# Conditioned hybrid block: convolution, stick-breaking attention, state-space mixers, gated FFN

A Trainium2 kernel in Tile, and a series of changes to it. Each change is traced through the code, then its result is given.

The kernel normalizes and modulates 512 tokens, then runs a short convolution, stick-breaking attention and a state-space scan, merges them through sigmoid gates and projections, and ends with a gated FFN. Most weights arrive in `chunks`, each group of a chunk loaded into one of three `wraw` slots; `split_piece` cuts weight chunks into high and low parts for `mm3`, while "mod" chunks go straight to `mod_acc`. `attention`, `ssd` and `mods_in_turn` are generators in `sides`, which `pump()` advances one yield at a time between main matmul groups. Results collect in eight PSUM `bank` slots and are read out by VectorE and ScalarE. Tile derives the semaphores; slots of a tag go to tiles in the order in which the code first writes them.

## The inputs

The reference program's inputs, by name, type and shape:

~~~text
x: float32 [1, 512, 1024]
c: float32 [1, 1024]
mod_w: float32 [1, 1024, 6144]
mod_b: float32 [1, 6144]
g_pre_mix: float32 [1, 1024]
g_post_mix: float32 [1, 1024]
g_pre_ffn: float32 [1, 1024]
g_post_ffn: float32 [1, 1024]
w_in: float32 [1, 1024, 5896]
sc_conv_w: float32 [1, 3, 256]
ssm_conv_w: float32 [1, 4, 768]
ssm_conv_b: float32 [1, 768]
ssm_dt_bias: float32 [1, 8]
ssm_a_log: float32 [1, 8]
ssm_d: float32 [1, 8]
ssm_norm_w: float32 [1, 512]
w_sc_out: float32 [1, 256, 1024]
w_sb_out: float32 [1, 256, 1024]
w_ssm_out: float32 [1, 512, 1024]
w_o: float32 [1, 1024, 1024]
w_ffn_in: float32 [1, 1024, 5632]
w_ffn_out: float32 [1, 2816, 1024]
~~~

## The kernel

This version passes the check below.

~~~python
from contextlib import ExitStack
import concourse.bass as bass
import concourse.tile as tile
from concourse import mybir
from concourse._compat import with_exitstack
F32 = mybir.dt.float32
FR = mybir.dt.float32r
AF = mybir.ActivationFunctionType
ALU = mybir.AluOpType
PSUM = bass.MemoryType.PSUM
P = 128
T = 512
NTB = T // P
D = 1024
KD = D // P
FFN = 2816
MF = FFN // P
EPS = 1e-6
NT2 = 39
LOOK = 3
LATE = 3
DBG = None
C_SCB, C_SCC, C_SCX = 0, 256, 512
C_Q, C_K, C_V = 768, 1024, 1280
C_Z, C_XBC, C_DT = 1536, 2048, 2816
C_GATE = (2824, 3848, 4872)
@with_exitstack
def hybrid_block(ctx: ExitStack, tc, x, c, mod_w, mod_b, g_pre_mix, g_post_mix, g_pre_ffn,
                 g_post_ffn, w_in, sc_conv_w, ssm_conv_w, ssm_conv_b, ssm_dt_bias, ssm_a_log,
                 ssm_d, ssm_norm_w, w_sc_out, w_sb_out, w_ssm_out, w_o, w_ffn_in, w_ffn_out,
                 out):
    nc = tc.nc
    vec, act, pool, pe = nc.vector, nc.scalar, nc.gpsimd, nc.tensor
    x, out = x[0], out[0]
    mod_w, mod_b, w_in = mod_w[0], mod_b[0], w_in[0]
    w_o, w_ffn_in, w_ffn_out = w_o[0], w_ffn_in[0], w_ffn_out[0]
    w_sc_out, w_sb_out, w_ssm_out = w_sc_out[0], w_sb_out[0], w_ssm_out[0]
    cp = ctx.enter_context(tc.tile_pool(name="cp", bufs=1))
    wp = ctx.enter_context(tc.tile_pool(name="wp", bufs=4))
    sm = ctx.enter_context(tc.tile_pool(name="sm", bufs=2))
    gp = ctx.enter_context(tc.tile_pool(name="gp", bufs=1))
    ps = ctx.enter_context(tc.tile_pool(name="ps", bufs=8, space=PSUM))
    def bank(name):
        return ps.tile([P, 512], F32, tag="bank", name=name)
    def dbg(name, ap):
        if DBG is not None:
            DBG(nc, name, ap)
    def half(hf):
        return slice(hf * 512, hf * 512 + 512)
    def blk(tb):
        return slice(tb * P, (tb + 1) * P)
    act.preload_act_table_set("natural_log_exp_and_others")
    hh = gp.tile([P, KD, T], FR, tag="h_hi", name="hh")
    hl = gp.tile([P, KD, T], FR, tag="h_lo", name="hl")
    ma = ExitStack()
    tp = ma.enter_context(tc.tile_pool(name="tp", bufs=1))
    def t2(name, dt=F32):
        return tp.tile([P, 512], dt, tag="t2", name=name, bufs=NT2)
    c8 = cp.tile([P, KD], F32, name="c8")
    nc.scalar.dma_start(c8, c[0].rearrange("(p r) -> p r", r=KD))
    def raw_tile():
        return wp.tile([P, 2048], F32, tag="wraw", name="wraw", bufs=3)
    def load_start(k):
        mwt = raw_tile().rearrange("p (r j n) -> p r j n", r=KD, j=2)
        for j in range(2):
            nc.sync.dma_start(
                mwt[:, :, j, :],
                mod_w[:, j * D + k * P:j * D + (k + 1) * P].rearrange("(p r) n -> p r n", r=KD))
        return mwt
    mws = {0: load_start(0)}
    NX = 5
    XM = (4, 5, 0, 1, 2)
    def load_wx(k):
        wr = tp.tile([P, NX * P], F32, tag="wxr", name="wxr", bufs=2)
        nc.sync.dma_start(wr[:, 0:2 * P], w_in[blk(k), C_XBC + 512:C_XBC + 768])
        nc.sync.dma_start(wr[:, 2 * P:], w_in[blk(k), C_XBC:C_XBC + (NX - 2) * P])
        return wr
    wrs = {}
    xn = [[t2("xn") for _ in range(2)] for _ in range(NTB)]
    for tb in range(NTB):
        if tb == NTB - 1:
            wrs[0] = load_wx(0)
        for hf in range(2):
            nc.sync.dma_start(xn[tb][hf], x[blk(tb), half(hf)])
    rows = cp.tile([P, P], F32, name="rows")
    R_GMIX, R_MODB, R_SC, R_SSM, R_CB, R_NW = 0, 8, 32, 38, 62, 68
    early = ((R_GMIX, g_pre_mix), (R_MODB, mod_b[0:2 * D].unsqueeze(0)))
    late = ((R_SC, sc_conv_w[0]), (R_SSM, ssm_conv_w[0]), (R_CB, ssm_conv_b),
            (R_NW, ssm_norm_w))
    def load_rows(eng, parts):
        for r0, src in parts:
            s2 = src.rearrange("a (r q) -> (a r) q", q=P)
            r0 = r0 + 32 if r0 >= 32 else r0
            eng.dma_start(rows[r0:r0 + s2.shape[0], :], s2)
    load_rows(nc.scalar, early)
    eps_c = cp.tile([P, 1], F32, name="eps_c")
    pool.memset(eps_c, EPS)
    one_c = cp.tile([P, 1], F32, name="one_c")
    pool.memset(one_c, 1.0)
    ident = cp.tile([P, P], F32, name="ident")
    pool.memset(ident, 0.0)
    pool.affine_select(out=ident, in_=ident, compare_op=ALU.not_equal, fill=1.0, base=0,
                       pattern=[[-1, P]], channel_multiplier=1)
    ones = cp.tile([P, P], F32, name="ones")
    pool.memset(ones, 1.0)
    onesr = cp.tile([P, P], FR, name="onesr")
    pool.memset(onesr.bitcast(F32), 1.0)
    load_rows(nc.gpsimd, late)
    dtb = cp.tile([P, 8], F32, name="dtb")
    nc.gpsimd.dma_start(dtb, ssm_dt_bias[0].partition_broadcast(P))
    aneg = cp.tile([P, 8], F32, name="aneg")
    nc.gpsimd.dma_start(aneg, ssm_a_log[0].partition_broadcast(P))
    dsk = cp.tile([P, 8], F32, name="dsk")
    nc.gpsimd.dma_start(dsk, ssm_d[0].partition_broadcast(P))
    sc8 = cp.tile([P, KD], F32, name="sc8")
    act.activation(sc8, c8, AF.Exp, scale=-1.0)
    vec.tensor_scalar(sc8, sc8, 1.0, None, op0=ALU.add)
    vec.reciprocal(sc8, sc8)
    vec.tensor_tensor(sc8, sc8, c8, ALU.mult)
    def rstd_from(dst, ssum, n):
        act.activation(dst, ssum, AF.Ln, scale=1.0 / n, bias=eps_c)
        act.activation(dst, dst, AF.Exp, scale=-0.5)
    def split(hi, lo, src):
        act.copy(hi, src)
        vec.tensor_tensor(lo, src, hi.bitcast(F32), ALU.subtract)
    def mm3(o, whi, wlo, xhi, xlo, start, stop):
        pe.matmul(o, whi, xhi, start=start, stop=False)
        pe.matmul(o, whi, xlo, start=False, stop=False)
        pe.matmul(o, wlo, xhi, start=False, stop=stop)
    def sigm(dst, src):
        act.activation(dst, src, AF.Exp, scale=-1.0)
        act.activation(dst, dst, AF.Ln, bias=one_c)
        act.activation(dst, dst, AF.Exp, scale=-1.0)
    chunks, pieces, raws = [], [], []
    at = {"dma": 0, "split": 0, "use": 0, "raw": 0}
    def w_cols(src, c0, n=256):
        chunks.append(("cols", [[(0, KD, src[:, c0:c0 + n])]], n, n // P))
    def w_rows(src, k0, nk, fs, ncol):
        chunks.append(("rows", [[(0, nk, src[k0 * P:(k0 + nk) * P, fs])]], ncol,
                       nk * ncol // 1024))
    def load_chunk():
        kind, groups, ncol, npc = chunks[at["dma"]]
        at["dma"] += 1
        got = []
        for parts in groups:
            raw = raw_tile()[:, 0:KD * 256 if kind != "cols" else KD * ncol]
            raw = raw.rearrange("p (k n) -> p k n", n=ncol)
            for k0, nk, src in parts:
                pat = "(p k) n -> p k n" if kind == "mod" else "(k p) n -> p k n"
                nc.sync.dma_start(raw[:, k0:k0 + nk, :], src.rearrange(pat, k=nk))
            got.append(raw)
        if kind == "mod":
            raws.append(got[0])
        for j in range(npc):
            for raw in got:
                pieces.append((kind, raw, ncol, j))
    def split_piece():
        while at["split"] >= len(pieces):
            load_chunk()
        kind, raw, ncol, j = pieces[at["split"]]
        n = {"cols": P, "v": 264, "rows": ncol}[kind]
        nk = {"cols": KD, "v": 2, "rows": 1024 // n}[kind]
        hi = wp.tile([P, 1024], FR, tag="whi", name="whi")[:, 0:nk * n]
        lo = wp.tile([P, 1024], FR, tag="wlo", name="wlo")[:, 0:nk * n]
        hi = hi.rearrange("p (k n) -> p k n", n=n)
        lo = lo.rearrange("p (k n) -> p k n", n=n)
        ks = slice(j * nk, (j + 1) * nk)
        if kind == "cols":
            split(hi, lo, raw[:, :, blk(j)])
        else:
            split(hi[:, :, 0:ncol], lo[:, :, 0:ncol], raw[:, ks, :])
        if kind == "v":
            split(hi[:, :, 256:264], lo[:, :, 256:264], wdr[:, ks, :])
        pieces[at["split"]] = (hi, lo)
        at["split"] += 1
    def piece():
        i = at["use"]
        at["use"] += 1
        while at["split"] < min(i + LOOK, n_pieces):
            split_piece()
        return pieces[i]
    def mod_chunk():
        i = at["raw"]
        at["raw"] += 1
        while len(raws) <= i:
            load_chunk()
        return raws[i]
    def mod_acc(acc, mw):
        vec.tensor_scalar(acc, mw[:, 0], sc8[:, 0:1], None, op0=ALU.mult)
        for r in range(1, KD):
            vec.scalar_tensor_tensor(acc, mw[:, r], sc8[:, r:r + 1], acc, op0=ALU.mult,
                                     op1=ALU.add)
    pv = bank("pv")
    pe.transpose(pv[:, 0:24], rows[0:24, :], ident[0:24, 0:24])
    V = cp.tile([P, 72], F32, name="V")
    vec.tensor_copy(V[:, 0:24], pv[:, 0:24])
    b1p = cp.tile([P, KD], F32, name="b1p")
    vec.tensor_scalar(b1p, V[:, R_MODB + 8:R_MODB + 16], 1.0, None, op0=ALU.add)
    def start_mod(k):
        mwt = mws.pop(k)
        acc = t2("smacc").rearrange("p (a n) -> p a n", a=2)
        mw2 = mwt.rearrange("p r j n -> p r (j n)")
        for r in range(KD):
            if r < 2:
                vec.tensor_scalar(acc[:, r, :], mw2[:, r], sc8[:, r:r + 1], None, op0=ALU.mult)
            else:
                vec.scalar_tensor_tensor(acc[:, r % 2, :], mw2[:, r], sc8[:, r:r + 1],
                                         acc[:, r % 2, :], op0=ALU.mult, op1=ALU.add)
        out_ = sm.tile([P, 256], F32, tag="macc", name="macc")
        vec.tensor_tensor(out_, acc[:, 0, :], acc[:, 1, :], ALU.add)
        return out_
    def start_w(k):
        wr = wrs.pop(k)
        wh = wp.tile([P, NX * P], FR, tag="whi", name="wxh")
        wl = wp.tile([P, NX * P], FR, tag="wlo", name="wxl")
        act.copy(wh, wr)
        pool.tensor_tensor(wl, wr, wh.bitcast(F32), ALU.subtract)
        return wh, wl
    accs = {0: start_mod(0)}
    ss = sm.tile([P, NTB, 2], F32, name="ss1", bufs=1)
    rs = sm.tile([P, NTB], F32, name="rs1", bufs=1)
    ws = {}
    for tb in range(NTB):
        if tb == NTB - 1:
            ws[0] = start_w(0)
        for hf in range(2):
            sq = t2("sqx")
            if hf == 0 or tb < NTB - 1:
                act.activation(sq, xn[tb][hf], AF.Square, accum_out=ss[:, tb, hf:hf + 1])
            else:
                vec.scalar_tensor_tensor(sq, xn[tb][hf], 1.0, xn[tb][hf], op0=ALU.mult,
                                         op1=ALU.mult, accum_out=ss[:, tb, hf:hf + 1])
        vec.tensor_tensor(rs[:, tb:tb + 1], ss[:, tb, 0:1], ss[:, tb, 1:2], ALU.add)
        rstd_from(rs[:, tb:tb + 1], rs[:, tb:tb + 1], D)
        vec.tensor_scalar(xn[tb][0], xn[tb][0], rs[:, tb:tb + 1], None, op0=ALU.mult)
    px = {m: bank(f"xbc{m}") for m in XM}
    def start_h(k):
        pm = bank("pm")
        for j in range(2):
            pe.matmul(pm[:, j:j + 1], accs[k][:, blk(j)], ones[:, 0:1], start=True, stop=True)
        col = sm.tile([P, 2], F32, tag="mcol", name="mcol")
        vec.tensor_scalar(col[:, 0:1], pm[:, 0:1], V[:, R_MODB + k:R_MODB + k + 1], None,
                          op0=ALU.add)
        vec.tensor_scalar(col[:, 1:2], pm[:, 1:2], b1p[:, k:k + 1],
                          V[:, R_GMIX + k:R_GMIX + k + 1], op0=ALU.add, op1=ALU.mult)
        pt = bank("pt")
        for tb in range(NTB):
            pe.transpose(pt[:, blk(tb)], xn[tb][k // 4][:, blk(k % 4)], ident)
        h32 = t2("h32")
        act.activation(hh[:, k, :], pt, AF.Identity, scale=col[:, 1:2], bias=col[:, 0:1])
        act.activation(h32, pt, AF.Identity, scale=col[:, 1:2], bias=col[:, 0:1])
        vec.tensor_tensor(hl[:, k, :], h32, hh[:, k, :].bitcast(F32), ALU.subtract)
    start_h(0)
    mws[1] = load_start(1)
    accs[1] = start_mod(1)
    for k in range(KD):
        if k + 1 < KD:
            wrs[k + 1] = load_wx(k + 1)
            ws[k + 1] = start_w(k + 1)
        if k + 2 < KD:
            mws[k + 2] = load_start(k + 2)
        wh, wl = ws.pop(k)
        for i in range(NX):
            mm3(px[XM[i]], wh[:, blk(i)], wl[:, blk(i)], hh[:, k, :], hl[:, k, :], k == 0,
                k == KD - 1)
            if i == 1 and k + 1 < KD:
                if k == 2:
                    for tb in range(NTB):
                        vec.tensor_scalar(xn[tb][1], xn[tb][1], rs[:, tb:tb + 1], None,
                                          op0=ALU.mult)
                start_h(k + 1)
                if k + 2 < KD:
                    accs[k + 2] = start_mod(k + 2)
    dbg("hh", hh.bitcast(F32))
    pv = bank("pv2")
    pe.transpose(pv[:, 32:72], rows[64:104, :], ident[64:104, 64:104])
    vec.tensor_copy(V[:, 32:72], pv[:, 32:72])
    ut = tp.tile([P, P], F32, name="ut")
    pool.affine_select(out=ut, in_=ones, compare_op=ALU.is_ge, fill=0.0, base=0,
                       pattern=[[1, P]], channel_multiplier=-1)
    negones = tp.tile([P, P], FR, name="negones")
    pool.memset(negones.bitcast(F32), -1.0)
    tmpt = t2("tmpt")
    pool.affine_select(out=tmpt[:, 0:P], in_=negones.bitcast(F32), compare_op=ALU.is_ge, fill=0.0,
                       base=0, pattern=[[-1, P]], channel_multiplier=1)
    negtri = tp.tile([P, P], FR, name="negtri")
    vec.tensor_copy(negtri, tmpt[:, 0:P])
    sel = tp.tile([40, 8, P], FR, name="sel")
    for q in range(2):
        s_ = t2("sel32")
        s4 = s_[0:40].rearrange("p (h t) -> p h t", h=4)
        pool.memset(s4, 0.0)
        for b in (0, -32):
            pool.affine_select(out=s4, in_=s4, compare_op=ALU.not_equal, fill=1.0,
                               base=b - 4 * q, pattern=[[-1, 4], [0, P]], channel_multiplier=1)
        vec.tensor_copy(sel[:, 4 * q:4 * q + 4, :], s4)
    act.activation(aneg, aneg, AF.Exp)
    vec.tensor_scalar(aneg, aneg, -1.0, None, op0=ALU.mult)
    dcol = cp.tile([P, 4], F32, name="dcol")
    d2 = dsk.rearrange("p (m e) -> p m e", e=2)
    vec.tensor_copy(dcol[0:64, :], d2[0:64, :, 0])
    vec.tensor_copy(dcol[64:128, :], d2[64:128, :, 1])
    x16 = gp.tile([P, 8, T], F32, tag="x16", name="xs")
    xs = [x16[:, m, :] for m in range(6)]
    vt = [x16[:, 6 + m, :] for m in range(2)]
    def ssm_conv(m, src):
        xp = tp.tile([P, T + 3], F32, tag="xp", name="xp", bufs=2)
        pool.memset(xp[:, 0:3], 0.0)
        act.copy(xp[:, 3:], src)
        cv = t2("cv")
        def wcol(k):
            return V[:, R_SSM + 6 * k + m:R_SSM + 6 * k + m + 1]
        vec.tensor_scalar(cv, xp[:, 3:], wcol(3), V[:, R_CB + m:R_CB + m + 1], op0=ALU.mult,
                          op1=ALU.add)
        for k in (2, 1, 0):
            vec.scalar_tensor_tensor(cv, xp[:, k:k + T], wcol(k), cv, op0=ALU.mult, op1=ALU.add)
        sigm(xs[m], cv)
        pool.tensor_tensor(xs[m], cv, xs[m], ALU.mult)
        dbg(f"xs{m}", xs[m])
    for m in XM:
        ssm_conv(m, px[m])
    def cm_tile(pt, w):
        for k in range(KD):
            mm3(pt, w[0][:, k, :], w[1][:, k, :], hh[:, k, :], hl[:, k, :], k == 0, k == KD - 1)
    def w_mod(part, q4):
        n0 = part * D + q4 * 256
        chunks.append(("mod", [[(0, KD, mod_w[:, n0:n0 + 256])]], 256, 0))
    def w_proj(mp):
        cs = slice(mp * 256, (mp + 1) * 256)
        chunks.append(("cols", [[(0, 2, w_sc_out[:, cs]), (2, 2, w_sb_out[:, cs]),
                                 (4, 4, w_ssm_out[:, cs])]], 256, 2))
    mods = [(p_, q4) for p_ in (2, 3, 4) for q4 in range(4)]
    MODS_AT = (1, 1, 2)
    w_cols(w_in, C_XBC + 384, P)
    chunks.append(("v", [[(0, KD, w_in[:, C_V:C_V + 256])]], 256, 4))
    for c0 in (C_Q, C_K, C_SCC, C_SCX, C_SCB, C_Z, C_Z + 256):
        w_cols(w_in, c0)
    for b in range(3):
        w_cols(w_in, C_GATE[b])
    nm = 0
    for mp in range(4):
        for j in range(3):
            if mp < 3:
                w_cols(w_in, C_GATE[j] + (mp + 1) * 256)
                for _ in range((2, 1, 1)[j]):
                    w_mod(*mods[nm])
                    nm += 1
        w_proj(mp)
    for _ in range(2):
        for kp in range(4):
            w_rows(w_o, 2 * kp, 2, slice(0, D), D)
    for mp in range(MF // 2):
        chunks.append(("cols", [[(0, KD, w_ffn_in[:, o + mp * 256:o + (mp + 1) * 256])]
                                for o in (0, FFN)], 256, 2))
    for hf in range(2):
        for k0 in range(0, MF, 4):
            w_rows(w_ffn_out, k0, min(4, MF - k0), half(hf), 512)
            if hf == 0 and k0 // 4 < 4:
                w_mod(5, k0 // 4)
    n_pieces = sum(ch[3] * len(ch[1]) for ch in chunks)
    dt = cp.tile([P, NTB, 8], F32, name="dt")
    wdr = cp.tile([P, KD, 8], F32, name="wdr")
    nc.gpsimd.dma_start(wdr, w_in[:, C_DT:C_DT + 8].rearrange("(k p) n -> p k n", p=P))
    px3 = bank("xbc3")
    cm_tile(px3, piece())
    pvts = [bank("pvt") for _ in range(NTB)]
    for k in range(KD):
        if k % 2 == 0:
            vh, vl = piece()
        for tb in range(NTB):
            mm3(pvts[tb][:, 0:264], hh[:, k, blk(tb)], hl[:, k, blk(tb)], vh[:, k % 2, :],
                vl[:, k % 2, :], k == 0, k == KD - 1)
    ssm_conv(3, px3)
    for tb in range(NTB):
        vec.tensor_tensor(dt[:, tb, :], pvts[tb][:, 256:264], dtb, ALU.add)
        act.copy(vt[tb // 2][:, (tb % 2) * 256:(tb % 2) * 256 + 256], pvts[tb][:, 0:256])
    def vblk(tb, h):
        return vt[tb // 2][:, (tb % 2) * 256 + h * 64:(tb % 2) * 256 + h * 64 + 64]
    def small(name):
        return sm.tile([P, NTB, 8], F32, tag="dts", name=name, bufs=4)
    e_ = small("e_")
    vec.scalar_tensor_tensor(e_, dt, -1.0, dt, op0=ALU.mult, op1=ALU.max)
    act.activation(e_, e_, AF.Exp, scale=-1.0)
    r_ = small("r_")
    vec.tensor_scalar(r_, e_, 2.0, None, op0=ALU.add)
    vec.reciprocal(r_, r_)
    vec.tensor_tensor(r_, r_, e_, ALU.mult)
    r2 = small("r2")
    vec.tensor_tensor(r2, r_, r_, ALU.mult)
    pl = small("pl")
    vec.tensor_scalar(pl, r2, 1.0 / 17.0, None, op0=ALU.mult)
    for n in (15, 13, 11, 9, 7, 5, 3):
        vec.scalar_tensor_tensor(pl, pl, 1.0 / n, r2, op0=ALU.add, op1=ALU.mult)
    vec.scalar_tensor_tensor(pl, pl, 1.0, r_, op0=ALU.add, op1=ALU.mult)
    vec.tensor_scalar(dt, dt, 0.0, None, op0=ALU.max)
    vec.scalar_tensor_tensor(dt, pl, 2.0, dt, op0=ALU.mult, op1=ALU.add)
    dbg("dt", dt)
    av = cp.tile([P, NTB, 8], F32, name="av")
    vec.tensor_tensor(av, dt, aneg.unsqueeze(1).to_broadcast([P, NTB, 8]), ALU.mult)
    qT = [t2("qT") for _ in range(2)]
    kz = [t2("kz") for _ in range(4)]
    for h in range(4):
        o = 64 - (h % 2) * 64
        pool.memset(kz[h][o:o + 64, :], 0.0)
    for m in range(2):
        pq = bank("pq")
        cm_tile(pq, piece())
        act.activation(qT[m], pq, AF.Copy, scale=0.125)
    for m in range(2):
        pk = bank("pk")
        cm_tile(pk, piece())
        act.copy(kz[2 * m][0:64, :], pk[0:64, :])
        act.copy(kz[2 * m + 1][64:128, :], pk[64:128, :])
    ybh = [t2("ybh", FR) for _ in range(2)]
    ybl = [t2("ybl", FR) for _ in range(2)]
    def causal(t_):
        t4 = t_.rearrange("p (h t) -> p h t", h=4)
        pool.affine_select(out=t4, in_=t4, compare_op=ALU.is_gt, fill=0.0, base=0,
                           pattern=[[0, 4], [1, P]], channel_multiplier=-1)
    def attention():
        state = {"sps": [], "atts": []}
        def first(i, cb):
            qs = slice(i * P, (i + 1) * P)
            pz = bank("pz")
            for h in range(4):
                pe.matmul(pz[:, h * P:(h + 1) * P], kz[h][:, cb * P:(cb + 1) * P],
                          qT[h // 2][:, qs], start=(h == 0), stop=(h == 3),
                          skip_group_check=True)
            e = t2("sb_e")
            act.activation(e, pz, AF.Abs)
            act.activation(e, e, AF.Exp, scale=-1.0)
            act.activation(e, e, AF.Ln, bias=one_c)
            vec.scalar_tensor_tensor(e, pz, 0.0, e, op0=ALU.max, op1=ALU.add)
            if cb == i:
                causal(e)
            sh = t2("sb_hi", FR)
            sl = t2("sb_lo", FR)
            vec.tensor_copy(sh, e)
            vec.tensor_tensor(sl, e, sh.bitcast(F32), ALU.subtract)
            return pz, sh, sl
        def second(i, cb, pz, sh, sl):
            if cb == i:
                state["sps"], state["atts"] = [], []
            terms = [(negtri, sh), (negtri, sl)]
            for a, b in state["sps"]:
                terms += [(negones, a), (negones, b)]
            for j, (w, s_) in enumerate(terms):
                pe.matmul(pz, w, s_, start=False, stop=(j == len(terms) - 1),
                          skip_group_check=True)
            state["sps"].append((sh, sl))
            a_ = t2("sb_at")
            act.activation(a_, pz, AF.Exp)
            if cb == i:
                causal(a_)
            state["atts"].append((cb, a_))
            return (i, state["atts"]) if cb == 0 else None
        def out_step(i, atts):
            qs = slice(i * P, (i + 1) * P)
            po = bank("po")
            for h in range(4):
                r0 = (h % 2) * 64
                for j, (cb, a_) in enumerate(atts):
                    pe.matmul(po[r0:r0 + 64, (h // 2) * P:(h // 2 + 1) * P], vblk(cb, h),
                              a_[:, h * P:(h + 1) * P], start=(j == 0),
                              stop=(j == len(atts) - 1))
            for a in range(2):
                act.copy(ybh[a][:, qs], po[:, a * P:(a + 1) * P])
                vec.tensor_tensor(ybl[a][:, qs], po[:, a * P:(a + 1) * P],
                                  ybh[a][:, qs].bitcast(F32), ALU.subtract)
        pend, out_ = None, None
        for i in range(NTB):
            for cb in range(i, -1, -1):
                nxt = (i, cb) + first(i, cb)
                if out_ is not None:
                    out_step(*out_)
                    out_ = None
                if pend is not None:
                    out_ = second(*pend)
                pend = nxt
                yield
        if out_ is not None:
            out_step(*out_)
        out_ = second(*pend)
        yield
        out_step(*out_)
        yield
    def v8(t):
        return t.rearrange("p (h d) -> p h d", h=8)
    ys, zs = [], []
    yc16 = gp.tile([P, 8, T], FR, tag="x16", name="yc")
    ych = [yc16[:, m, :] for m in range(4)]
    ycl = [yc16[:, 4 + m, :] for m in range(4)]
    def ssd():
        pa = bank("pa")
        a2 = av.rearrange("p t n -> p (t n)")
        pe.matmul(pa[:, 0:32], ut, a2, start=True, stop=True)
        pe.matmul(pa[:, 32:64], ones, a2, start=True, stop=True)
        acs = cp.tile([P, 5, 8], F32, name="acs")
        tot = sm.tile([P, NTB, 8], F32, name="tot", bufs=1)
        vec.tensor_copy(tot, pa[:, 32:64].rearrange("p (a n) -> p a n", a=4))
        vec.tensor_copy(acs[:, 0:4, :], pa[:, 0:32].rearrange("p (a n) -> p a n", a=4))
        for tb in (1, 3):
            vec.tensor_tensor(acs[:, tb, :], acs[:, tb, :], tot[:, tb - 1, :], ALU.add)
        vec.tensor_tensor(acs[:, 4, :], tot[:, 0, :], tot[:, 1, :], ALU.add)
        xdt = []
        for tb in range(NTB):
            pt = bank("ptx")
            for m in range(4):
                pe.transpose(pt[:, m * P:(m + 1) * P], xs[m][:, tb * P:(tb + 1) * P], ident)
            xd = t2("xdt")
            vec.tensor_tensor(v8(xd), v8(pt), dt[:, tb, :].unsqueeze(2).to_broadcast([P, 8, 64]),
                              ALU.mult)
            xdt.append(v8(xd))
            if tb % 2:
                yield
        ptb = bank("ptb")
        for tb in range(2):
            pe.transpose(ptb[:, tb * P:(tb + 1) * P], xs[4][:, tb * P:(tb + 1) * P], ident)
        btok = tp.tile([P, 2, P], F32, name="btok", bufs=1)
        act.copy(btok, ptb[:, 0:256].rearrange("p (a n) -> p a n", a=2))
        pr = bank("pr")
        for tb in range(NTB):
            pe.transpose(pr[0:8, tb * P:(tb + 1) * P], acs[:, tb, :], ident)
        acr = t2("acr", FR)
        pool.memset(acr[0:40].bitcast(F32), 0.0)
        vec.tensor_copy(acr[0:8, :], pr[0:8, :])
        vec.tensor_tensor(acr[32:40, :], pr[0:8, :], acr[0:8, :].bitcast(F32), ALU.subtract)
        wend = sm.tile([P, 2, 8], F32, name="wend")
        vec.tensor_tensor(wend, acs[:, 4:5, :].to_broadcast([P, 2, 8]), acs[:, 0:2, :],
                          ALU.subtract)
        act.activation(wend, wend, AF.Exp)
        xend = []
        for tb in range(2):
            xe = t2("xend")
            vec.tensor_tensor(v8(xe), xdt[tb],
                              wend[:, tb, :].unsqueeze(2).to_broadcast([P, 8, 64]), ALU.mult)
            xend.append(xe)
        yield
        cbm = []
        for g in range(2):
            gs = slice(g * 64, (g + 1) * 64)
            bz = t2("bz")
            pool.memset(bz[64 - g * 64:128 - g * 64, :], 0.0)
            vec.tensor_copy(bz[gs, :], xs[4][gs, :])
            for ch in range(2):
                m_ = t2("cbm")
                pcb = bank("pcb")
                for j in range(2):
                    tb = 2 * ch + j
                    n = 256 - j * P
                    pe.matmul(pcb[:, j * 256:j * 256 + n], bz[:, tb * P:(tb + 1) * P],
                              xs[5][:, tb * P:tb * P + n], start=True, stop=True)
                act.copy(m_[:, 0:384], pcb[:, 0:384])
                for o in (0, 256):
                    blk = m_[:, o:o + P]
                    pool.affine_select(out=blk, in_=blk, compare_op=ALU.is_ge, fill=0.0, base=0,
                                       pattern=[[1, P]], channel_multiplier=-1)
                cbm.append(m_)
        pst = bank("pst")
        for g in range(2):
            for tb in range(2):
                pe.matmul(pst[g * 64:(g + 1) * 64, 0:256], btok[:, tb, g * 64:(g + 1) * 64],
                          xend[tb][:, g * 256:(g + 1) * 256], start=(tb == 0), stop=(tb == 1))
        prev = t2("prev")
        pool.memset(prev, 0.0)
        for g in range(2):
            gs = slice(g * 64, (g + 1) * 64)
            act.copy(prev[gs, g * 256:(g + 1) * 256], pst[gs, 0:256])
        prev = v8(prev)
        yield
        def decays(h):
            g = h // 4
            pb = bank("pb")
            pe.matmul(pb, sel[:, h, :], acr[0:40], start=True, stop=True)
            ce = t2("ce")
            act.activation(ce[:, 0:256], pb[:, 256:512], AF.Exp)
            decs = []
            for ch in range(2):
                dec = t2("dec")
                for j in range(2):
                    tb = 2 * ch + j
                    n = 256 - j * P
                    vec.tensor_scalar(dec[:, j * 256:j * 256 + n], pb[:, tb * P:tb * P + n],
                                      acs[:, tb, h:h + 1], 0.0, op0=ALU.subtract, op1=ALU.min)
                act.activation(dec[:, 0:384], dec[:, 0:384], AF.Exp)
                pool.tensor_tensor(dec[:, 0:384], dec[:, 0:384], cbm[2 * g + ch][:, 0:384],
                                   ALU.mult)
                decs.append(dec)
            vec.tensor_tensor(ce[:, 0:256], ce[:, 0:256], xs[5][:, 256:512], ALU.mult)
            return decs, ce
        def apply(h, py, decs, ce):
            rsl = slice((h % 2) * 64, (h % 2) * 64 + 64)
            for ch in range(2):
                for j in range(2):
                    tb = 2 * ch + j
                    n = 256 - j * P
                    pe.matmul(py[rsl, tb * P:tb * P + n], xdt[tb][:, h, :],
                              decs[ch][:, j * 256:j * 256 + n], start=(j == 0),
                              stop=(j == 1 and ch == 0), skip_group_check=True)
            pe.matmul(py[rsl, 256:512], prev[:, h, :], ce[:, 0:256], start=False, stop=True,
                      skip_group_check=True)
            if h % 2:
                m = h // 2
                y = t2("ys")
                vec.scalar_tensor_tensor(y, xs[m], dcol[:, m:m + 1], py, op0=ALU.mult,
                                         op1=ALU.add)
                ys.append(y)
                dbg(f"ys{m}", y)
        queue, py = [], None
        for h in range(8):
            queue.append((h, decays(h)))
            yield
            if len(queue) > 1:
                h0, d = queue.pop(0)
                if h0 % 2 == 0:
                    py = bank("py")
                apply(h0, py, *d)
        apply(7, py, *queue.pop(0)[1])
        yield
        while len(zs) < 4:
            yield
        for g in range(2):
            sqs = []
            for j in range(2):
                m = 2 * g + j
                vec.tensor_tensor(ys[m], ys[m], zs[m], ALU.mult)
                sq = t2("sqy")
                act.activation(sq, ys[m], AF.Square)
                sh, sl = t2("sqh", FR), t2("sql", FR)
                split(sh, sl, sq)
                sqs += [sh, sl]
            yield
            pg = bank("pg")
            for j in range(4):
                pe.matmul(pg, onesr, sqs[j], start=(j == 0), stop=(j == 3))
            rg = t2("rg")
            rstd_from(rg, pg, 256)
            for j in range(2):
                m = 2 * g + j
                vec.scalar_tensor_tensor(ys[m], ys[m], V[:, R_NW + m:R_NW + m + 1], rg,
                                         op0=ALU.mult, op1=ALU.mult)
                split(ych[m], ycl[m], ys[m])
                dbg(f"yc{m}", ys[m])
        yield
    sides = []
    def pump():
        for g in list(sides):
            if next(g, "end") == "end":
                sides.remove(g)
    sides += [attention(), ssd()]
    yah = [t2("yah", FR) for _ in range(2)]
    yal = [t2("yal", FR) for _ in range(2)]
    cvs = []
    for m in range(2):
        p1 = bank("pscc")
        cm_tile(p1, piece())
        cc = t2("cc")
        act.copy(cc, p1)
        cvs.append(cc)
    pump()
    for m in range(2):
        p2 = bank("pscx")
        cm_tile(p2, piece())
        up = tp.tile([P, T + 3], F32, tag="xp", name="up", bufs=2)
        pool.memset(up[:, 0:2], 0.0)
        vec.tensor_tensor(up[:, 2:T + 2], p2, cvs[m], ALU.mult)
        cv = cvs[m]
        def wcol(k):
            return V[:, R_SC + 2 * k + m:R_SC + 2 * k + m + 1]
        vec.tensor_scalar(cv, up[:, 2:T + 2], wcol(2), None, op0=ALU.mult)
        for k in (1, 0):
            vec.scalar_tensor_tensor(cv, up[:, k:k + T], wcol(k), cv, op0=ALU.mult, op1=ALU.add)
        pump()
    for m in range(2):
        p3 = bank("pscb")
        cm_tile(p3, piece())
        vec.tensor_tensor(cvs[m], p3, cvs[m], ALU.mult)
        split(yah[m], yal[m], cvs[m])
        dbg(f"ya{m}", cvs[m])
        pump()
    for m in range(4):
        pz = bank("pzz")
        cm_tile(pz, piece())
        sg = t2("sgz")
        sigm(sg, pz)
        vec.tensor_tensor(sg, sg, pz, ALU.mult)
        zs.append(sg)
        pump()
    def gate():
        pgt = bank("pgt")
        cm_tile(pgt, piece())
        gt = t2("gate")
        sigm(gt, pgt)
        pump()
        return gt
    gts = [gate() for _ in range(6)]
    while sides:
        pump()
    G1, SH, SC = ([t2(n) for _ in range(2)] for n in ("G1", "SH", "SC"))
    rows_of = {2: (G1, g_post_mix, 0.0), 3: (SH, None, 0.0), 4: (SC, g_pre_ffn, 1.0)}
    def mods_in_turn(steps, rest):
        def sums(part, q4):
            dsts, gain, plus = rows_of[part]
            n0 = part * D + q4 * 256
            if gain is not None and q4 % 2 == 0:
                nc.gpsimd.dma_start(dsts[q4 // 2],
                                    gain[0, q4 * 256:q4 * 256 + 512].partition_broadcast(P))
            brow = sm.tile([1, 256], F32, tag="brow", name="brow", bufs=2)
            nc.gpsimd.dma_start(brow, mod_b[n0:n0 + 256].unsqueeze(0))
            acc = sm.tile([P, 256], F32, tag="macc", name="macc2")
            mod_acc(acc, mod_chunk())
            vec.tensor_tensor(acc[0:1, :], acc[0:1, :], brow, ALU.add)
            am = sm.tile([P, 2, 256], FR, tag="mah", name="mah", bufs=1)
            split(am[:, 0, :], am[:, 1, :], acc)
            return am
        def row(part, q4, am):
            dsts, gain, plus = rows_of[part]
            dst = dsts[q4 // 2][:, (q4 % 2) * 256:(q4 % 2) * 256 + 256]
            pm = bank("pmr")
            pe.matmul(pm[:, 0:256], onesr, am[:, 0, :], start=True, stop=False)
            pe.matmul(pm[:, 0:256], onesr, am[:, 1, :], start=False, stop=True)
            if gain is None:
                act.copy(dst, pm[:, 0:256])
            else:
                vec.scalar_tensor_tensor(dst, pm[:, 0:256], plus, dst, op0=ALU.add,
                                         op1=ALU.mult)
        last = None
        for n, st_ in enumerate(steps):
            if last is not None:
                row(*last)
            last = st_ + (sums(*st_),)
            yield
            if rest and n % 2:
                yield
        yield
        row(*last)
    mh, ml = [], []
    sides.append(mods_in_turn(mods, True))
    for mp in range(4):
        nxt = []
        if mp < 3:
            nxt = [gate() for _ in range(6)]
        else:
            while sides:
                pump()
        for j in range(2):
            m = 2 * mp + j
            hi, lo = piece()
            acc = None
            for b, (k0, nk, bh, bl) in enumerate(((0, 2, yah, yal), (2, 2, ybh, ybl),
                                                  (4, 4, ych, ycl))):
                pb = bank("pbr")
                for k in range(nk):
                    mm3(pb, hi[:, k0 + k, :], lo[:, k0 + k, :], bh[k], bl[k], k == 0,
                        k == nk - 1)
                gt = gts[2 * b + j]
                vec.tensor_tensor(gt, gt, pb, ALU.mult)
                if b:
                    vec.tensor_tensor(gt, gt, acc, ALU.add)
                acc = gt
            mh.append(t2("mh", FR))
            ml.append(t2("ml", FR))
            split(mh[m], ml[m], acc)
            dbg(f"mg{m}", acc)
        gts = nxt
    h2h = gp.tile([P, KD, T], FR, tag="h_hi", name="h2h")
    h2l = gp.tile([P, KD, T], FR, tag="h_lo", name="h2l")
    x1 = gp.tile([P, NTB, D], F32, tag="x16", name="x1")
    for tb in range(NTB):
        nc.gpsimd.dma_start(x1[:, tb, :], x[blk(tb), :])
    def wo_mm(pos, tb, w, k):
        for hf in range(2):
            mm3(pos[hf], mh[k][:, blk(tb)], ml[k][:, blk(tb)], w[0][:, 0, half(hf)],
                w[1][:, 0, half(hf)], k == 0, k == KD - 1)
    def x1_chain(tb, pos):
        st = sm.tile([P, 6], F32, tag="st", name="st", bufs=4)
        for hf in range(2):
            sq = t2("sq2")
            act.activation(sq, pos[hf], AF.Square, accum_out=st[:, hf:hf + 1])
        vec.tensor_tensor(st[:, 0:1], st[:, 0:1], st[:, 1:2], ALU.add)
        rstd_from(st[:, 2:3], st[:, 0:1], D)
        xms = []
        for hf in range(2):
            t_ = t2("t2k")
            xv = x1[:, tb, half(hf)]
            vec.scalar_tensor_tensor(t_, pos[hf], st[:, 2:3], G1[hf], op0=ALU.mult,
                                     op1=ALU.mult)
            vec.tensor_tensor(xv, xv, t_, ALU.add)
            act.activation(t_, xv, AF.Square, accum_out=st[:, 3 + hf:4 + hf])
            xm = t2("xm")
            pool.tensor_tensor(xm, xv, SC[hf], ALU.mult)
            xms.append(xm)
        vec.tensor_tensor(st[:, 3:4], st[:, 3:4], st[:, 4:5], ALU.add)
        rstd_from(st[:, 5:6], st[:, 3:4], D)
        for hf in range(2):
            vec.scalar_tensor_tensor(xms[hf], xms[hf], st[:, 5:6], SH[hf], op0=ALU.mult,
                                     op1=ALU.add)
        return xms
    def h2_tiles(tb, xms):
        for q in range(2):
            pt = bank("pt2")
            for j in range(4):
                pe.transpose(pt[:, blk(j)], xms[q][:, blk(j)], ident)
            p3 = pt.rearrange("p (k t) -> p k t", k=4)
            dst = slice(4 * q, 4 * q + 4)
            act.copy(h2h[:, dst, blk(tb)], p3)
            vec.tensor_tensor(h2l[:, dst, blk(tb)], p3, h2h[:, dst, blk(tb)].bitcast(F32),
                              ALU.subtract)
    todo = []
    for tp2 in range(2):
        tbs = (2 * tp2, 2 * tp2 + 1)
        pos = {tb: [bank("pwo") for _ in range(2)] for tb in tbs}
        ws = {}
        for k in range(KD - LATE):
            ws[k] = piece()
            for tb in tbs:
                wo_mm(pos[tb], tb, ws[k], k)
            if todo and k >= 2:
                h2_tiles(*todo.pop(0))
        for k in range(KD - LATE, KD):
            ws[k] = piece()
        for tb in tbs:
            for k in range(KD - LATE, KD):
                wo_mm(pos[tb], tb, ws[k], k)
            todo.append((tb, x1_chain(tb, pos[tb])))
    def ffn_mm(pt, w, ts, first, last):
        for k in range(KD):
            mm3(pt[:, ts], w[0][:, k, :], w[1][:, k, :], h2h[:, k, ts], h2l[:, k, ts], k == 0,
                k == KD - 1)
    lo_t, hi_t, all_t = slice(0, 256), slice(256, 512), slice(0, 512)
    pf = {}
    fw = {}
    for i in range(4):
        pf[i], fw[i] = bank("pf"), piece()
        ffn_mm(pf[i], fw[i], lo_t, True, False)
        if i == 1:
            h2_tiles(*todo.pop(0))
    h2_tiles(*todo.pop(0))
    dbg("x1", x1)
    ma.close()
    fp = ctx.enter_context(tc.tile_pool(name="fp", bufs=1))
    fq = ctx.enter_context(tc.tile_pool(name="fq", bufs=2))
    fh = fp.tile([P, MF, T], FR, name="fh")
    fl = fp.tile([P, MF, T], FR, name="fl")
    for i in range(4):
        ffn_mm(pf[i], fw[i], hi_t, False, True)
    for m in range(MF):
        if m < 2:
            pg, pu = pf[2 * m], pf[2 * m + 1]
        else:
            pg, pu = bank("pfg"), bank("pfu")
            for pt in (pg, pu):
                ffn_mm(pt, piece(), all_t, True, True)
        f = fq.tile([P, T], F32, tag="f", name="f")
        sigm(f, pg)
        vec.tensor_tensor(f, f, pg, ALU.mult)
        vec.tensor_tensor(f, f, pu, ALU.mult)
        split(fh[:, m, :], fl[:, m, :], f)
    so = sm.tile([P, NTB, 4], F32, name="so", bufs=1)
    y0 = gp.tile([P, NTB, 512], F32, tag="h_hi", name="y0")
    tt = gp.tile([P, 8, 512], F32, tag="h_lo", name="tt")
    G2 = [tt[:, 0, :], tt[:, 1, :]]
    rows_of[5] = (G2, g_post_ffn, 0.0)
    def fo_mm(o, tb, w, k0):
        for k in range(2):
            mm3(o, fh[:, k0 + k, blk(tb)], fl[:, k0 + k, blk(tb)], w[0][:, k, :], w[1][:, k, :],
                k0 + k == 0, k0 + k == MF - 1)
    NPF = MF // 2
    for hf in range(2):
        acc = [bank(f"pfo{tb}") for tb in range(NTB)]
        ws = {}
        for i in range(NPF - LATE):
            w = piece()
            for tb in range(NTB):
                fo_mm(acc[tb], tb, w, 2 * i)
            if hf == 0:
                if i == 0:
                    sides.append(mods_in_turn([(5, q4) for q4 in range(4)], False))
                pump()
        for i in range(NPF - LATE, NPF):
            ws[i] = piece()
        for tb in range(NTB):
            for i in range(NPF - LATE, NPF):
                fo_mm(acc[tb], tb, ws[i], 2 * i)
            act.activation(tt[:, 2 + tb, :], acc[tb], AF.Square, accum_out=so[:, tb, hf:hf + 1])
            if hf == 0:
                vec.tensor_tensor(y0[:, tb, :], acc[tb], G2[0], ALU.mult)
                continue
            xa, xb = x1[:, tb, 0:512], x1[:, tb, 512:1024]
            y1 = tt[:, 6 + tb % 2, :]
            vec.tensor_tensor(y1, acc[tb], G2[1], ALU.mult)
            vec.tensor_tensor(so[:, tb, 2:3], so[:, tb, 0:1], so[:, tb, 1:2], ALU.add)
            rstd_from(so[:, tb, 3:4], so[:, tb, 2:3], D)
            vec.scalar_tensor_tensor(xa, y0[:, tb, :], so[:, tb, 3:4], xa, op0=ALU.mult,
                                     op1=ALU.add)
            nc.sync.dma_start(out[blk(tb), 0:512], xa)
            vec.scalar_tensor_tensor(xb, y1, so[:, tb, 3:4], xb, op0=ALU.mult, op1=ALU.add)
            nc.scalar.dma_start(out[blk(tb), 512:1024], xb)
_INS = ['x', 'c', 'mod_w', 'mod_b', 'g_pre_mix', 'g_post_mix', 'g_pre_ffn', 'g_post_ffn', 'w_in',
        'sc_conv_w', 'ssm_conv_w', 'ssm_conv_b', 'ssm_dt_bias', 'ssm_a_log', 'ssm_d',
        'ssm_norm_w', 'w_sc_out', 'w_sb_out', 'w_ssm_out', 'w_o', 'w_ffn_in', 'w_ffn_out']
_OUTS = [((1, 512, 1024), 'float32')]
def kernel(**inputs):
    import numpy as _np
    import concourse.bacc as _bacc
    from concourse.bass_utils import run_bass_kernel_spmd as _run
    nc = _bacc.Bacc("TRN2", target_bir_lowering=False, num_devices=1)
    arrays, args = {}, []
    for name in _INS:
        a = _np.ascontiguousarray(inputs[name])
        arrays[f"in_{name}_dram"] = a
        args.append(nc.dram_tensor(f"in_{name}_dram", a.shape, mybir.dt.from_np(a.dtype),
                                   kind="ExternalInput").ap())
    for i, (shape, dtype) in enumerate(_OUTS):
        args.append(nc.dram_tensor(f"out_{i}_dram", shape, mybir.dt.from_np(_np.dtype(dtype)),
                                   kind="ExternalOutput").ap())
    with tile.TileContext(nc) as tc:
        hybrid_block(tc, *args)
    r = _run(nc, [arrays], core_ids=[0])
    return r.results[0]["out_0_dram"]
~~~

## The check

Each version is built for the chip and then run in the instruction-level simulator with its race detector on. The run must end, and the outputs must be finite and agree with the reference within bounds. A version can fail by a data race (a PSUM bank conflict among them), a semaphore race, a deadlock, NaN or inf, wrong values, a read of memory that it has not written, or a refusal by the build. The simulator fills memory that was never written with NaN and refuses most reads of bytes that still belong to an earlier tile. Tile gives a tile its slot at its first write; tiles of one tag take their slots in the order in which the code first writes them, while other ready work may be reordered; a deadlock over slots is found when the kernel is built.

## Change 1, to the kernel above

~~~diff
--- before.py
+++ after.py
@@ -342,9 +342,9 @@
         for j in range(3):
             if mp < 3:
                 w_cols(w_in, C_GATE[j] + (mp + 1) * 256)
-                for _ in range((2, 1, 1)[j]):
-                    w_mod(*mods[nm])
-                    nm += 1
+            if nm < len(mods):
+                w_mod(*mods[nm])
+                nm += 1
         w_proj(mp)
     for _ in range(2):
         for kp in range(4):
@@ -698,44 +698,36 @@
         pump()
     G1, SH, SC = ([t2(n) for _ in range(2)] for n in ("G1", "SH", "SC"))
     rows_of = {2: (G1, g_post_mix, 0.0), 3: (SH, None, 0.0), 4: (SC, g_pre_ffn, 1.0)}
-    def mods_in_turn(steps, rest):
-        def sums(part, q4):
-            dsts, gain, plus = rows_of[part]
-            n0 = part * D + q4 * 256
-            if gain is not None and q4 % 2 == 0:
-                nc.gpsimd.dma_start(dsts[q4 // 2],
-                                    gain[0, q4 * 256:q4 * 256 + 512].partition_broadcast(P))
-            brow = sm.tile([1, 256], F32, tag="brow", name="brow", bufs=2)
-            nc.gpsimd.dma_start(brow, mod_b[n0:n0 + 256].unsqueeze(0))
-            acc = sm.tile([P, 256], F32, tag="macc", name="macc2")
-            mod_acc(acc, mod_chunk())
-            vec.tensor_tensor(acc[0:1, :], acc[0:1, :], brow, ALU.add)
-            am = sm.tile([P, 2, 256], FR, tag="mah", name="mah", bufs=1)
-            split(am[:, 0, :], am[:, 1, :], acc)
-            return am
-        def row(part, q4, am):
-            dsts, gain, plus = rows_of[part]
-            dst = dsts[q4 // 2][:, (q4 % 2) * 256:(q4 % 2) * 256 + 256]
-            pm = bank("pmr")
-            pe.matmul(pm[:, 0:256], onesr, am[:, 0, :], start=True, stop=False)
-            pe.matmul(pm[:, 0:256], onesr, am[:, 1, :], start=False, stop=True)
-            if gain is None:
-                act.copy(dst, pm[:, 0:256])
-            else:
-                vec.scalar_tensor_tensor(dst, pm[:, 0:256], plus, dst, op0=ALU.add,
-                                         op1=ALU.mult)
-        last = None
-        for n, st_ in enumerate(steps):
-            if last is not None:
-                row(*last)
-            last = st_ + (sums(*st_),)
+    def mod_step(part, q4):
+        dsts, gain, plus = rows_of[part]
+        n0 = part * D + q4 * 256
+        if gain is not None and q4 % 2 == 0:
+            nc.gpsimd.dma_start(dsts[q4 // 2],
+                                gain[0, q4 * 256:q4 * 256 + 512].partition_broadcast(P))
+        dst = dsts[q4 // 2][:, (q4 % 2) * 256:(q4 % 2) * 256 + 256]
+        brow = sm.tile([1, 256], F32, tag="brow", name="brow", bufs=2)
+        nc.gpsimd.dma_start(brow, mod_b[n0:n0 + 256].unsqueeze(0))
+        acc = sm.tile([P, 256], F32, tag="macc", name="macc2")
+        mod_acc(acc, mod_chunk())
+        vec.tensor_tensor(acc[0:1, :], acc[0:1, :], brow, ALU.add)
+        ah = sm.tile([P, 256], FR, tag="mah", name="mah", bufs=1)
+        al = sm.tile([P, 256], FR, tag="mal", name="mal", bufs=1)
+        split(ah, al, acc)
+        yield
+        yield
+        pm = bank("pmr")
+        pe.matmul(pm[:, 0:256], onesr, ah, start=True, stop=False)
+        pe.matmul(pm[:, 0:256], onesr, al, start=False, stop=True)
+        if gain is None:
+            act.copy(dst, pm[:, 0:256])
+        else:
+            vec.scalar_tensor_tensor(dst, pm[:, 0:256], plus, dst, op0=ALU.add, op1=ALU.mult)
+    def mods_in_turn(steps):
+        for st_ in steps:
+            yield from mod_step(*st_)
             yield
-            if rest and n % 2:
-                yield
-        yield
-        row(*last)
     mh, ml = [], []
-    sides.append(mods_in_turn(mods, True))
+    sides.append(mods_in_turn(mods))
     for mp in range(4):
         nxt = []
         if mp < 3:
@@ -875,7 +867,7 @@
                 fo_mm(acc[tb], tb, w, 2 * i)
             if hf == 0:
                 if i == 0:
-                    sides.append(mods_in_turn([(5, q4) for q4 in range(4)], False))
+                    sides.append(mods_in_turn([(5, q4) for q4 in range(4)]))
                 pump()
         for i in range(NPF - LATE, NPF):
             ws[i] = piece()
~~~

The change queues one `mod_w` chunk after each gate position across all four `mp` rounds and replaces the overlapped `sums`/`row` generator with `mod_step`, which spans three pumps per step. Two things are to be checked: whether each mod chunk's `wraw` slot is released without waiting on weight pieces loaded behind it, and whether every part-5 step writes its quarter of `G2` before `G2` is read.

`macc` has two slots and `mah` one, so the `mod_acc` of step n waits for the split of step n-2, and that split for row n-3. Row n-3 runs at pump 3n-6, and its `pmr` bank is first written after the `pgt` of gate piece 3n-6. Up to n = 8, chunk n stands behind 2n+2 gate pieces, never fewer than 3n-6. Chunks 9 to 11 need rows 6 to 8, drained behind projection 2, which is loaded ahead of them. No `wraw` slot waits on a piece behind it.

For part 5, `pump()` runs once per `i` in `range(NPF - LATE)` while `hf == 0`: 11 - 3 = 8 calls. Steps start at pumps 1, 4, 7 and 10; their rows fall at 3, 6, 9 and 12. Pump 7 fills all of `G2[1]` with `g_post_ffn` by DMA, and pumps 9 and 12 never come, because `hf` 1 pumps nothing. `vec.tensor_tensor(y1, acc[tb], G2[1], ALU.mult)` therefore multiplies by the bare gain. Output columns 512 to 1023 are finite and wrong.

Verdict: it gives wrong values.

Result: the version gave wrong values.

~~~text
output 0 (1, 512, 1024): relative error 6.132e-01 (under 2e-2 is asked for); farthest at (0, 184, 681): 3.1488986015319824 for -6.149977684020996
~~~

## Change 2, to the kernel above

~~~diff
--- before.py
+++ after.py
@@ -339,12 +339,12 @@
         w_cols(w_in, C_GATE[b])
     nm = 0
     for mp in range(4):
-        for j in range(3):
+        for b in range(3):
             if mp < 3:
-                w_cols(w_in, C_GATE[j] + (mp + 1) * 256)
-                for _ in range((2, 1, 1)[j]):
+                for _ in range(MODS_AT[b]):
                     w_mod(*mods[nm])
                     nm += 1
+                w_cols(w_in, C_GATE[b] + (mp + 1) * 256)
         w_proj(mp)
     for _ in range(2):
         for kp in range(4):
@@ -394,7 +394,6 @@
     vec.scalar_tensor_tensor(pl, pl, 1.0, r_, op0=ALU.add, op1=ALU.mult)
     vec.tensor_scalar(dt, dt, 0.0, None, op0=ALU.max)
     vec.scalar_tensor_tensor(dt, pl, 2.0, dt, op0=ALU.mult, op1=ALU.add)
-    dbg("dt", dt)
     av = cp.tile([P, NTB, 8], F32, name="av")
     vec.tensor_tensor(av, dt, aneg.unsqueeze(1).to_broadcast([P, NTB, 8]), ALU.mult)
     qT = [t2("qT") for _ in range(2)]
~~~

The change queues each round's mod chunks ahead of the gate chunk they accompany, in counts taken from `MODS_AT`, and deletes the `dbg` call on `dt`. Two things are to be checked: whether a mod chunk's `wraw` slot can be released by its `mod_acc` without waiting on gate pieces loaded behind it, and whether `chunks` still supplies all twelve `mods` and every gate piece in consumption order.

In `mods_in_turn(mods, True)` step 2m sums at pump 3m+1 and step 2m+1 at pump 3m+2; each row but the last is issued in the pump where the next step sums. `macc` has two slots and `mah` one, so the `mod_acc` of step n waits for row n-3. The `pmr` bank of a row at pump p is first written after the `pgt` of gate piece p. In round r, mods 4r to 4r+3 now stand behind 6r, 6r+2, 6r+4 and 6r+4 gate pieces, and the rows they wait for run at pumps 6r-2, 6r-1, 6r+1 and 6r+2. Each pump number is the smaller, and the previous round's projection is also queued ahead. Every `wraw` slot is thus freed by pieces loaded before it.

`MODS_AT` is `(1, 1, 2)`, four mods in each of three rounds, which makes the twelve of `mods`, appended in list order as `mod_chunk` hands them out. Gate chunks still enter as `C_GATE[0]`, `C_GATE[1]`, `C_GATE[2]`, then `w_proj(mp)`, matching six `gate()` calls and two `piece()` calls. With `DBG = None`, `dbg` emits nothing.

Verdict: it passes the check.

Result: the version passed the check.

## Change 3, to the kernel above

~~~diff
--- before.py
+++ after.py
@@ -698,51 +698,40 @@
         pump()
     G1, SH, SC = ([t2(n) for _ in range(2)] for n in ("G1", "SH", "SC"))
     rows_of = {2: (G1, g_post_mix, 0.0), 3: (SH, None, 0.0), 4: (SC, g_pre_ffn, 1.0)}
-    def mods_in_turn(steps, rest):
-        def sums(part, q4):
-            dsts, gain, plus = rows_of[part]
-            n0 = part * D + q4 * 256
-            if gain is not None and q4 % 2 == 0:
-                nc.gpsimd.dma_start(dsts[q4 // 2],
-                                    gain[0, q4 * 256:q4 * 256 + 512].partition_broadcast(P))
-            brow = sm.tile([1, 256], F32, tag="brow", name="brow", bufs=2)
-            nc.gpsimd.dma_start(brow, mod_b[n0:n0 + 256].unsqueeze(0))
-            acc = sm.tile([P, 256], F32, tag="macc", name="macc2")
-            mod_acc(acc, mod_chunk())
-            vec.tensor_tensor(acc[0:1, :], acc[0:1, :], brow, ALU.add)
-            am = sm.tile([P, 2, 256], FR, tag="mah", name="mah", bufs=1)
-            split(am[:, 0, :], am[:, 1, :], acc)
-            return am
-        def row(part, q4, am):
-            dsts, gain, plus = rows_of[part]
-            dst = dsts[q4 // 2][:, (q4 % 2) * 256:(q4 % 2) * 256 + 256]
-            pm = bank("pmr")
-            pe.matmul(pm[:, 0:256], onesr, am[:, 0, :], start=True, stop=False)
-            pe.matmul(pm[:, 0:256], onesr, am[:, 1, :], start=False, stop=True)
-            if gain is None:
-                act.copy(dst, pm[:, 0:256])
-            else:
-                vec.scalar_tensor_tensor(dst, pm[:, 0:256], plus, dst, op0=ALU.add,
-                                         op1=ALU.mult)
-        last = None
-        for n, st_ in enumerate(steps):
-            if last is not None:
-                row(*last)
-            last = st_ + (sums(*st_),)
+    def mod_step(part, q4):
+        dsts, gain, plus = rows_of[part]
+        n0 = part * D + q4 * 256
+        if gain is not None and q4 % 2 == 0:
+            nc.gpsimd.dma_start(dsts[q4 // 2],
+                                gain[0, q4 * 256:q4 * 256 + 512].partition_broadcast(P))
+        dst = dsts[q4 // 2][:, (q4 % 2) * 256:(q4 % 2) * 256 + 256]
+        brow = sm.tile([1, 256], F32, tag="brow", name="brow", bufs=2)
+        nc.gpsimd.dma_start(brow, mod_b[n0:n0 + 256].unsqueeze(0))
+        acc = sm.tile([P, 256], F32, tag="macc", name="macc2")
+        mod_acc(acc, mod_chunk())
+        vec.tensor_tensor(acc[0:1, :], acc[0:1, :], brow, ALU.add)
+        ah = sm.tile([P, 256], FR, tag="mah", name="mah", bufs=1)
+        al = sm.tile([P, 256], FR, tag="mal", name="mal", bufs=1)
+        split(ah, al, acc)
+        yield
+        yield
+        pm = bank("pmr")
+        pe.matmul(pm[:, 0:256], onesr, ah, start=True, stop=False)
+        pe.matmul(pm[:, 0:256], onesr, al, start=False, stop=True)
+        if gain is None:
+            act.copy(dst, pm[:, 0:256])
+        else:
+            vec.scalar_tensor_tensor(dst, pm[:, 0:256], plus, dst, op0=ALU.add, op1=ALU.mult)
+    def mods_in_turn(steps):
+        for st_ in steps:
+            yield from mod_step(*st_)
             yield
-            if rest and n % 2:
-                yield
-        yield
-        row(*last)
     mh, ml = [], []
-    sides.append(mods_in_turn(mods, True))
+    sides.append(mods_in_turn(mods))
     for mp in range(4):
         nxt = []
         if mp < 3:
             nxt = [gate() for _ in range(6)]
-        else:
-            while sides:
-                pump()
         for j in range(2):
             m = 2 * mp + j
             hi, lo = piece()
@@ -875,7 +864,7 @@
                 fo_mm(acc[tb], tb, w, 2 * i)
             if hf == 0:
                 if i == 0:
-                    sides.append(mods_in_turn([(5, q4) for q4 in range(4)], False))
+                    sides.append(mods_in_turn([(5, q4) for q4 in range(4)]))
                 pump()
         for i in range(NPF - LATE, NPF):
             ws[i] = piece()
~~~

The change replaces the overlapped `sums`/`row` generator with `mod_step`, which spans three pumps per step, and removes the loop that drained `sides` at `mp` equal to 3. Two things are to be checked: whether all of `SH` and `SC` is written before `x1_chain` reads it, and whether each mod chunk's `wraw` slot is released without waiting on weight pieces loaded behind it.

Step n now begins at pump 3n+1 and issues its row at pump 3n+3, and the `gate()` calls give 18 pumps. Only steps 0 to 5 run by then: part 2 and half of part 3. `SH[1]` and both `SC` tiles have no write ahead of `x1_chain`, a fault in itself, but the build already sticks in the round of `mp` 2.

The chunks there stand in this order: mod 7, projection 1, first gate chunk, mod 8, mod 9, second gate chunk. Mod 7 is read by the eighth `mod_acc`. With two `macc` slots it waits for the sixth one's split, in step 5; with one `mah` slot that split waits for the row of step 4. This row runs at pump 15, and its `pmr` bank is first written after the `pgt` of gate piece 15, the first piece of the second gate chunk. Mods 8 and 9 belong to still later `mod_acc` calls. Mods 7, 8 and 9 so hold all three `wraw` slots; the second gate chunk waits for one, and mod 7 waits for that chunk.

Verdict: it deadlocks.

Result: the version deadlocked.

~~~text
DeadlockException: Deadlock detected!
Tile x1_3282 (needed by I-3283, InstDMACopy from kernel.py::759) is waiting for a slot of tag 'x16' of pool 'gp' (bufs=1); all of that tag's slots are held by yc_1031.
Tile mah_3034 (needed by I-3036, InstTensorCopy from kernel.py::124) is waiting for a slot of tag 'mah' (without tag= or offset=, a tile's tag is its name) of pool 'sm' (bufs=1); all of that tag's slots are held by mah_2911.
Tile macc2_5382 (needed by I-5383, InstTensorScalarPtr from kernel.py::189) is waiting for a slot of tag 'macc' of pool 'sm' (bufs=2); all of that tag's slots are held by macc2_3024, macc2_5365.
[cut]
~~~
